# A change to a kernel

A Trainium2 kernel in raw Bass. Each change is traced through the code before it is run; then its result is given, and at the end why.

## The inputs

From the reference program:

~~~python
D_MODEL = 1024
BATCH = 1
SEQ = 512
DEPTH = 1
CHUNK = 64
HEAD_DIM = 64
SWA_Q_HEADS = 8
SWA_KV_HEADS = 2
SWA_WINDOW = 128
WINDOW_CHUNKS = SWA_WINDOW // CHUNK
SWA_BLOCK = 128
FOX_HEADS = 4
SB_HEADS = 4
ATTN_BLOCK = 128
MIX_HEADS = SWA_Q_HEADS + FOX_HEADS + SB_HEADS
MIX_WIDTH = MIX_HEADS * HEAD_DIM
A_Q = SWA_Q_HEADS * HEAD_DIM
A_KV = SWA_KV_HEADS * HEAD_DIM
B_W = FOX_HEADS * HEAD_DIM
C_W = SB_HEADS * HEAD_DIM
IN_SPLITS = (A_Q, A_KV, A_KV, B_W, B_W, B_W, FOX_HEADS, C_W, C_W, C_W)
IN_WIDTH = A_Q + 2 * A_KV + 3 * B_W + FOX_HEADS + 3 * C_W
N_EXPERTS = 32
TOP_K = 4
D_EXPERT = D_MODEL
SWIGLU_LIMIT = 7.0
SWIGLU_ALPHA = 1.702
EXPERT_BLOCK = 256
EPS = 1e-5
kernel_name = "hybrid_chunk_causal_swa_fox_stickbreak_moe"
_drawn_inputs = setup_inputs
def setup_inputs(seed: int = 0) -> dict:
    key = jax.random.key(seed)
    ks = jax.random.split(key, 20)
    nrm = lambda k, shape, s: jax.random.normal(k, shape, jnp.float32) * s
    d = D_MODEL
    return {
        "x": nrm(ks[0], (BATCH, SEQ, d), 1.0),
        "c": nrm(ks[1], (BATCH, d), 1.0),
        "norm1_gain": 1.0 + nrm(ks[2], (DEPTH, d), 0.05),
        "norm2_gain": 1.0 + nrm(ks[3], (DEPTH, d), 0.05),
        "ada_w": nrm(ks[4], (DEPTH, d, 6 * d), 0.5 * d ** -0.5),
        "ada_b": nrm(ks[5], (DEPTH, 6 * d), 0.02),
        "w_in": nrm(ks[6], (DEPTH, d, IN_WIDTH), d ** -0.5),
        "attn_sinks": nrm(ks[7], (DEPTH, SWA_Q_HEADS), 1.0),
        "forget_bias": 1.0 + nrm(ks[8], (DEPTH, FOX_HEADS), 0.5),
        "mix_out_gain": 1.0 + nrm(ks[9], (DEPTH, MIX_WIDTH), 0.05),
        "w_out": nrm(ks[10], (DEPTH, MIX_WIDTH, d), MIX_WIDTH ** -0.5),
        "router_w": nrm(ks[11], (DEPTH, d, N_EXPERTS), d ** -0.5),
        "router_b": nrm(ks[12], (DEPTH, N_EXPERTS), 0.01),
        "expert_w_gate_up": nrm(ks[13], (DEPTH, N_EXPERTS, d, 2 * D_EXPERT), d ** -0.5),
        "expert_b_gate_up": nrm(ks[14], (DEPTH, N_EXPERTS, 2 * D_EXPERT), 0.02),
        "expert_w_down": nrm(ks[15], (DEPTH, N_EXPERTS, D_EXPERT, d), D_EXPERT ** -0.5),
        "expert_b_down": nrm(ks[16], (DEPTH, N_EXPERTS, d), 0.02),
        "final_gain": 1.0 + nrm(ks[17], (d,), 0.05),
    }
def setup_inputs(seed=0):
    import zlib
    import numpy as np
    out = dict(_drawn_inputs(seed))
    spreads = {}
    factors = {'attn_sinks': 64.0,
     'mix_out_gain': 2.738,
     'router_b': 12.698,
     'expert_b_gate_up': 8.0,
     'expert_b_down': 21.518}
    for name, (base, spread) in spreads.items():
        noise = np.random.default_rng([zlib.crc32(name.encode()), seed]).standard_normal(out[name].shape)
        drawn = base * np.exp(spread * noise) if base else spread * noise
        out[name] = __import__('jax').numpy.asarray(drawn.astype(out[name].dtype))
    for name, factor in factors.items():
        out[name] = (out[name] * factor).astype(out[name].dtype)
    return out
~~~

## The kernel

This version passes the check below. Parts that the changes do not touch are left out, as marked.

~~~python
from contextlib import ExitStack
import concourse.bass as bass
from concourse import mybir
F32 = mybir.dt.float32
F32R = mybir.dt.float32r
I32 = mybir.dt.int32
U32 = mybir.dt.uint32
ALU = mybir.AluOpType
ACT = mybir.ActivationFunctionType
AX = mybir.AxisListType
P = 128
SEQ, D = 512, 1024
NT, NK = SEQ // P, D // P
HD = 64
CW = 512
SWA_Q, SWA_KV, FOX, SB = 8, 2, 4, 4
HEADS = SWA_Q + FOX + SB
NE, TOPK = 32, 4
MAX_PASSES = NE + (SEQ * TOPK - NE) // P
NP_TAB = MAX_PASSES + 1
AB = 3
LIMIT, ALPHA, EPS = 7.0, 1.702, 1e-5
NEG = -1e30
QSCALE = HD ** -0.5
SLOTS = 6
KQ = 2
SPLITS = 8
GU_CHUNKS, DN_CHUNKS = 2 * D // CW, D // CW
CHUNKS = GU_CHUNKS + DN_CHUNKS
UPC = NK // KQ
UNITS = CHUNKS * UPC
POOL_Q = 1
USEMS = 8
UTURNS = UNITS // USEMS
LEAD = 2
C_QA, C_KA, C_VA = 0, 512, 640
C_QF, C_KF, C_VF, C_FL = 768, 1024, 1280, 1536
C_QS, C_KS, C_VS = 1540, 1796, 2052
KB = 1024
def build_program(nc, x, c, norm1_gain, norm2_gain, ada_w, ada_b, w_in, attn_sinks, forget_bias,
                  mix_out_gain, w_out, router_w, router_b, w_gu, b_gu, w_dn, b_dn, final_gain, out):
    ctx = ExitStack()
    with ctx:
        base = (nc.sbuf_base + 31) // 32 * 32
        def at(name, shape, dt, offset):
            return nc.alloc_sbuf_tensor_at(name, shape, dt, offset=base + offset)
        ring = at("ring", [P, SLOTS, NK, CW], F32, 0)
        cursor = [96 * KB]
        def small(name, shape, dt):
            size = 4
            for s in shape[1:]:
                size *= s
            t = at(name, shape, dt, cursor[0])
            cursor[0] += (size + 31) // 32 * 32
            return t
# ... lines 56 to 76 left out
        R0 = 101 * KB
        R1, R2, R3, R4 = R0 + 16 * KB, R0 + 32 * KB, R0 + 48 * KB, R0 + 86 * KB
        x_in = at("x_in", [P, NT, D], F32, R0)
        o = at("o", [P, NT, D], F32, R0)
# ... lines 81 to 90 left out
        h2T = at("h2T", [P, NK, SEQ], F32, R2)
        qaT = at("qaT", [P, 4, SEQ], F32, R3)
        kaT = at("kaT", [P, SEQ], F32, R3 + 8 * KB)
        qfT = at("qfT", [P, 2, SEQ], F32, R3 + 10 * KB)
        kfT = at("kfT", [P, 2, SEQ], F32, R3 + 14 * KB)
        qsT = at("qsT", [P, 2, SEQ], F32, R3 + 18 * KB)
        ksT = at("ksT", [P, 2, SEQ], F32, R3 + 22 * KB)
        va = at("va", [P, NT, 2 * HD], F32, R3 + 26 * KB)
        va_mid = at("va_mid", [P, 3, 2 * HD], F32, R3 + 28 * KB)
        vs = at("vs", [P, NT, 4 * HD], F32, R3 + 29 * KB + 512)
        vf = at("vf", [P, NT, 4 * HD], F32, R3 + 33 * KB + 512)
        mod2 = at("mod2", [P, 4 * D], F32, R3)
        resid = at("resid", [P, NT, D], F32, R3 + 16 * KB)
        head_gain = at("head_gain", [P, NK], F32, R3 + 37 * KB + 512)
        square = at("square", [P, D], F32, R4 + 4 * KB)
        mod_row = at("mod_row", [1, 2, CW], F32, R4 + 12 * KB)
# ... lines 107 to 113 left out
        tri_strict = at("tri_strict", [P, P], F32, R4 + 18 * KB)
        low_strict = at("low_strict", [P, P], F32, R4 + 18 * KB + 512)
        causal_add = at("causal_add", [P, P], F32, R4 + 19 * KB)
        tail = R4 + 20 * KB
        flog = at("flog", [P, NT, FOX], F32, tail)
        fwork = at("fwork", [P, NT, FOX], F32, tail + 64)
        fbias = at("fbias", [P, FOX], F32, tail + 128)
        cumf_col = at("cumf_col", [P, NT, FOX], F32, tail + 160)
        mrow = at("mrow", [P, 40, 4], F32, tail + 224)
        tail2 = R3 + 37 * KB + 544
        sinkd = at("sinkd", [P, 8, 4], F32, tail2)
        lrow = at("lrow", [P, 8, 4], F32, tail2 + 128)
        lfox = at("lfox", [P, NT, FOX], F32, tail2 + 256)
        mtmp = at("mtmp", [P, 4], F32, tail2 + 320)
        c_col = at("c_col", [P, 4, NK], F32, tail2 + 352)
        assert base + tail + 864 <= nc.sbuf_usable_end
        osq = at("osq", [P, D], F32, R4 + 12 * KB)
        hss = at("hss", [P, NT, HEADS], F32, R4 + 19 * KB + 512)
        gain2 = at("gain2", [P, D], F32, R4 + 8 * KB)
        rw = at("rw", [P, NK, NE], F32, R3 + 32 * KB)
        rb = at("rb", [P, NE], F32, R3 + 33 * KB)
        logit = at("logit", [P, NT, NE], F32, R3 + 33 * KB + 128)
        top = at("top", [P, NT, 8], F32, R3 + 33 * KB + 640)
        topi = at("topi", [P, NT, 8], U32, R3 + 33 * KB + 768)
        topf = at("topf", [P, NT, TOPK], F32, R3 + 33 * KB + 896)
        hot = at("hot", [P, NT, TOPK, NE], F32, R3 + 34 * KB + 128)
        mask = at("mask", [P, NT, NE], F32, R3 + 36 * KB + 128)
        gates_e = at("gates_e", [P, NT, NE], F32, R3 + 36 * KB + 640)
        gsum = at("gsum", [P, NT, 2], F32, R3 + 37 * KB + 128)
        rest = R2
        hot_w = at("hot_w", [P, NT, TOPK, NE], F32, rest)
        count = at("count", [P, NE], F32, rest + 2 * KB)
        nblk = at("nblk", [P, 2, NE], F32, rest + 2 * KB + 128)
        pend = at("pend", [P, NE], F32, rest + 2 * KB + 384)
        start = at("start", [P, NE], F32, rest + 2 * KB + 640)
        from_pass = at("from_pass", [P, NE], F32, rest + 2 * KB + 768)
        over = at("over", [P, 2, NE], F32, rest + 3 * KB + 256)
        pass_col = at("pass_col", [P, 2], F32, rest + 3 * KB + 512)
        pass_diag = at("pass_diag", [P, 2, NP_TAB], F32, rest + 4 * KB)
        gT = at("gT", [NE, NT, P], F32, rest + 9 * KB + 256)
        bdn = at("bdn", [NE, D], F32, R1 + 8 * KB)
        bgu = at("bgu", [P, CW], F32, R1 + 12 * KB)
        m = [R0]
        def moe(name, shape, dt):
            size = 4
            for s in shape[1:]:
                size *= s
            t = at(name, shape, dt, m[0])
            m[0] += size
            return t
        w_hi = moe("w_hi", [P, SPLITS, KQ, CW], F32R)
        w_lo = moe("w_lo", [P, SPLITS, KQ, CW], F32R)
        aT_hi = moe("aT_hi", [P, NK, P], F32R)
        aT_lo = moe("aT_lo", [P, NK, P], F32R)
        glu = moe("glu", [P, 2, CW // 2], F32)
        lin = moe("lin", [P, 2, CW // 2], F32)
        sig = moe("sig", [P, 2, CW // 2], F32)
        act_out = moe("act_out", [P, 2, CW // 2], F32)
        y_row = moe("y_row", [P, D], F32)
        gate2_row = moe("gate2_row", [P, D], F32)
        x_rows = moe("x_rows", [P, D], F32)
        xT_hi = moe("xT_hi", [P, NK, P], F32R)
        xT_lo = moe("xT_lo", [P, NK, P], F32R)
        bgu_hi = moe("bgu_hi", [P, CW], F32R)
        bgu_lo = moe("bgu_lo", [P, CW], F32R)
        pick = moe("pick", [P, NT, P], F32)
        ids = moe("ids", [P, 8], I32)
        pass_slots = at("pass_slots", [P, P], F32, R0 - 512)
        pick_e = moe("pick_e", [P, P], F32R)
        assert base + m[0] <= nc.sbuf_usable_end, (base + m[0], nc.sbuf_usable_end)
        y_tok = ring
        res_f = at("res_f", [P, NT, D], F32, R2)
        gain_f = at("gain_f", [P, D], F32, R2 + 20 * KB)
        acc = at("acc", [P, NT, D], F32, R2 + 24 * KB)
        junk_f = at("junk_f", [P, D], F32, R2 + 40 * KB)
        bank = [ctx.enter_context(nc.psum_tensor(f"bank{i}", [P, 512], F32)) for i in range(8)]
        y_dram = nc.dram_tensor("y_slots", [SEQ * TOPK + P, D], F32, kind="Internal").ap()
        h2_dram = nc.dram_tensor("h2_rows", [SEQ, D], F32, kind="Internal").ap()
        res_dram = nc.dram_tensor("residual", [NT, P, D], F32, kind="Internal").ap()
        mod_dram = nc.dram_tensor("mod_row_dram", [1, 4 * D], F32, kind="Internal").ap()
        def sem(name):
            return ctx.enter_context(nc.semaphore(name))
# ... lines 196 to 218 left out
        bdn_ready = sem("bdn_ready")
        gt_done, gt_read, gb_done, resid_ready, res_stored, bgu_ready = (sem(n) for n in (
            "gt_done", "gt_read", "gb_done", "resid_ready", "res_stored", "bgu_ready"))
        split_hi = [sem(f"split_hi{i}") for i in range(USEMS)]
        split_lo = [sem(f"split_lo{i}") for i in range(USEMS)]
# ... lines 224 to 245 left out
        PROJ = [(0, "T", t * P, qaT[:, t, :], QSCALE) for t in range(4)]
# ... lines 247 to 249 left out
        QK_JOBS = len(PROJ)
# ... lines 251 to 254 left out
        SWA_JOBS = len(PROJ)
# ... lines 256 to 258 left out
        SB_JOBS = len(PROJ)
        PROJ += [(3, "V", (0, 256 + FOX, [n * P]), (vf[:, n, :], flog[:, n, :]), 1.0) for n in range(NT)]
        GATE_JOBS = len(PROJ)
# ... lines 262 to 268 left out
        JOBS_OF = {-1: list(range(QK_JOBS, SWA_JOBS))}
        for j in range(SWA_JOBS, len(PROJ)):
            JOBS_OF.setdefault(j - SWA_JOBS, []).append(j)
        def ada_chunk(i):
            return [(0, CW, ada_v[:, :, i * CW:(i + 1) * CW])]
        STREAM = [(ada_chunk(i), ada_done, i + 1) for i in range(4)]
# ... lines 275 to 292 left out
        OUT0 = len(STREAM)
        STREAM += [([(0, CW, wout_v[:, :, i * CW:(i + 1) * CW])], mix_done, 2 * NT) for i in range(2)]
        RING0 = SLOTS - 1
        def slot_at(g):
            return g % RING0
        def load_done(g, part):
            return heads_loaded if g == proj_chunk[0] and part < 2 else ring_loaded[slot_at(g)]
        loads = [0] * SLOTS
        ring_value = []
        for g, (parts, _, _) in enumerate(STREAM):
            loads[slot_at(g)] += sum(load_done(g, part) is ring_loaded[slot_at(g)] for part in range(len(parts)))
            ring_value.append(16 * loads[slot_at(g)])
        G0 = len(STREAM)
        EXPERT_SLOTS = [slot_at(G0), slot_at(G0 + 1), slot_at(G0 + 2), SLOTS - 1, slot_at(G0 + 3), slot_at(G0 + 4)]
        EXPERT_FREE = [STREAM[G0 - RING0 + i][1:] for i in range(3)] + [None] + [STREAM[G0 - RING0 + i][1:] for i in (3, 4)]
        def slot_of(ch):
            return EXPERT_SLOTS[ch]
        ADA_STEPS = [(m, k) for m in range(len(ada2_chunk)) for k in range(NK)]
        STEPS_TO = [min(min(3 * (j + 1), 24) + 4 * max(0, j - 9), len(ADA_STEPS)) for j in range(len(PROJ))]
        def ada_chunks_over(j):
            return STEPS_TO[j] // NK if j >= 0 else 0
        load0 = [loads[slot_of(ch)] + 1 for ch in range(CHUNKS)]
        def expert_chunk(e, ch):
            src, n = (w_gu, ch) if ch < GU_CHUNKS else (w_dn, ch - GU_CHUNKS)
            return src[0, bass.ds(e, 1)].rearrange("a (k p) n -> p (a k) n", p=P)[:, :, n * CW:(n + 1) * CW]
        ATT = [("swa", ch, 0) for ch in range(SEQ // HD)]
        SB0 = len(ATT)
        ATT += [("sb", n, h) for n in range(NT) for h in range(SB)]
        FOX0 = len(ATT)
        ATT += [("fox", n, h) for n in range(NT) for h in range(FOX)]
        NU = len(ATT)
        def tile_at(u, later):
            n, r = divmod(u - later - FOX0, FOX)
            return n if r == FOX - 1 and 0 <= n < NT else None
        def heads_bank(n, half):
            return bank[half] if n == NT - 1 else bank[6 + half]
        def mix_bank(n, half):
            return bank[2 + half] if n == NT - 1 else bank[6 + half]
        GB_BANKS = (4, 5, 0, 2, 3, 1)
        PT2 = SB0 + 10
        N_CONST = 19
        def turns(eng, p):
            return [eng.snap(p * UTURNS + (i + 1)) for i in range(UTURNS + 1)]
        def pt_bank(u):
            return bank[2] if u < PT2 else bank[2 + u % 2]
        block = ctx.enter_context(nc.Block())
        @block.sync
        def _(sp):
            for g, (parts, _, _) in enumerate(STREAM):
                s = slot_at(g)
                if g >= RING0:
                    sp.wait_ge(STREAM[g - RING0][1], STREAM[g - RING0][2])
                for part, (a, b, src) in enumerate(parts):
                    sp.dma_start(ring[:, s, :, a:b], src).then_inc(load_done(g, part), 16)
            for ch in range(CHUNKS):
                if EXPERT_FREE[ch] is None:
                    sp.wait_ge(pv_done, NU)
                else:
                    sp.wait_ge(EXPERT_FREE[ch][0], EXPERT_FREE[ch][1])
                sp.dma_start(ring[:, slot_of(ch)], expert_chunk(0, ch)).then_inc(ring_loaded[slot_of(ch)], 16)
            sp.wait_ge(tables_ready, 1)
            n_passes = sp.value_load(passes_i[0:1, 0:1], min_val=NE, max_val=MAX_PASSES)
            with sp.Fori(1, n_passes + 1) as p:
                e_now = sp.value_load(etab_i[0:1, bass.ds(p, 1)], min_val=0, max_val=NE - 1)
                e_before = sp.value_load(etab_i[0:1, bass.ds(p - 1, 1)], min_val=0, max_val=NE - 1)
                done = [sp.snap(p * UTURNS + (i + 1 - UTURNS)) for i in range(UTURNS)]
                before = {v: sp.snap(p * 16 + (v - 1) * 16) for v in sorted(set(load0))}
                with sp.If(e_now != e_before):
                    for ch in range(CHUNKS):
                        src = expert_chunk(e_now, ch)
                        for last in (UPC * ch + POOL_Q, UPC * ch + UPC - 1):
                            sp.wait_ge(split_lo[last % USEMS], done[last // USEMS])
                        sp.dma_start(ring[:, slot_of(ch)], src).then_inc(ring_loaded[slot_of(ch)], 16)
                with sp.Else():
                    for ch in range(CHUNKS):
                        sp.wait_ge(ring_loaded[slot_of(ch)], before[load0[ch]])
                        sp.sem_inc(ring_loaded[slot_of(ch)], 16)
                sp.nop()
        @block.gpsimd
        def _(pool):
# ... lines 373 to 415 left out
            def fetch_tokens():
                g.indirect_dma_start(
                    out=x_rows[:], out_offset=None, in_=h2_dram, in_offset=bass.IndirectOffsetOnAxis(ap=ids[:, 0:1], axis=0),
                    bounds_check=SEQ - 1, oob_is_err=True).then_inc(x_rows_got, 16)
            def split_low(j):
                ch, q = divmod(j, UPC)
                g.tensor_tensor(w_lo[:, j % SPLITS], ring[:, slot_of(ch), KQ * q:KQ * q + KQ, :],
                                w_hi[:, j % SPLITS].bitcast(F32), ALU.subtract).then_inc(split_lo[j % USEMS], 1)
# ... lines 424 to 427 left out
            for ch in range(LEAD):
                pool.wait_ge(split_hi[ch * UPC + POOL_Q], 1)
                split_low(ch * UPC + POOL_Q)
            n_passes = pool.value_load(passes_i[0:1, 0:1], min_val=NE, max_val=MAX_PASSES)
            pool.wait_ge(resid_ready, 2 * NT)
            pool.dma_start(gate2_row[:], mod_dram[:, 3 * D:4 * D].broadcast_to([P, D])).then_inc(y_stored, 16)
            pool.wait_ge(y_stored, 16)
            with pool.Fori(0, n_passes) as p:
# ... lines 436 to 441 left out
                for step in range(1, CHUNKS + 1):
                    ch = step - 1
                    if ch < GU_CHUNKS:
# ... lines 445 to 453 left out
                        if ch == 1:
                            fetch_tokens()
                    j = (step + LEAD - 1) * UPC + POOL_Q
                    pool.wait_ge(split_hi[j % USEMS], turn[j // USEMS])
                    split_low(j % UNITS)
                for hf in range(DN_CHUNKS):
                    pool.wait_ge(y_ready[hf], p2)
                    cs = slice(hf * CW, (hf + 1) * CW)
                    g.tensor_tensor(y_row[:, cs], y_row[:, cs], gate2_row[:, cs], ALU.mult).then_inc(y_scaled, 1)
                pool.wait_ge(y_scaled, scaled)
                pool.dma_start(y_at, y_row[:]).then_inc(y_stored, 16)
# ... lines 465 to 472 left out
        def _(sc):
            a = nc.scalar
            chain = [0]
            def link(ins):
                chain[0] += 1
                ins.then_inc(act_chain, 1)
                sc.wait_ge(act_chain, chain[0])
# ... lines 480 to 500 left out
            def x_transposed(n):
                for half in range(2):
                    sc.wait_ge(ht_done, 2 * n + half + 1)
                    a.copy(hT[:, 4 * half:4 * half + 4, n * P:(n + 1) * P],
                           bank[4 + 2 * (n % 2) + half][:].rearrange("p (k t) -> p k t", k=4)).then_inc(ht_read, 1)
# ... lines 506 to 510 left out
            def softplus():
                sc.wait_ge(fz_ready, 1)
                link(a.activation(fwork[:], flog[:], ACT.Abs))
                link(a.activation(fwork[:], fwork[:], ACT.Exp, scale=-1.0))
                a.activation(fwork[:], fwork[:], ACT.Ln, bias=1.0).then_inc(fl_ready, 1)
            def transposed(u):
                kind, n, _ = ATT[u]
                rows = HD if (kind, n) == ("swa", 0) else P
                cols = SEQ if kind == "swa" else (n + 1) * P
                sc.wait_ge(pt_done, u + 1)
                if u >= AB:
                    sc.wait_ge(pv_done, u - AB + 1)
                a.copy(probT[0:rows, u % AB, 0:cols], pt_bank(u)[0:rows, 0:cols]).then_inc(pt_read, 1)
            def outputs(u):
                kind, n, h = ATT[u]
                if kind == "swa" and n % 2 == 1:
                    sc.wait_ge(pv_done, u + 1)
                    a.copy(o[:, n // 2, 0:512], bank[4 + (n // 2) % 2][:]).then_inc(o_read_a, 1)
                if kind == "sb" and h == SB - 1:
                    sc.wait_ge(pv_done, u + 1)
                    a.copy(o[:, n, 768:1024], bank[4 + n % 2][:, 0:256]).then_inc(o_read_a, 1)
            def head_sqrt(n):
                sc.wait_ge(hss_ready, n + 1)
                a.activation(hss[:, n, :], hss[:, n, :], ACT.Sqrt).then_inc(hstd_ready, 1)
            def mixed(n, half):
                sc.wait_ge(mix_done, 2 * n + half + 1)
                a.copy(o[:, n, half * CW:(half + 1) * CW], mix_bank(n, half)[:]).then_inc(mix_read, 1)
            def late_loads():
                sc.wait_ge(score_done, NU)
                sc.wait_ge(row_stored, 16 * len(ada2_chunk))
                sc.dma_start(mod2[:], mod_dram.broadcast_to([P, 4 * D])).then_inc(late_got, 16)
                sc.dma_start(rw[:], router_w[0].rearrange("(k p) e -> p k e", p=P)).then_inc(late_got, 16)
                sc.dma_start(rb[:], router_b.broadcast_to([P, NE])).then_inc(late_got, 16)
                sc.dma_start(gain2[:], norm2_gain.broadcast_to([P, D])).then_inc(late_got, 16)
                sc.dma_start(resid[:], xv).then_inc(x_again, 16)
                sc.dma_start(bdn[:], b_dn[0]).then_inc(bdn_got, 16)
                for n in range(4):
                    sc.dma_start(bgu[32 * n:32 * n + 32, :], b_gu[0, :, n * CW:(n + 1) * CW]).then_inc(bgu_got, 16)
# ... lines 549 to 590 left out
            def h2_out(n):
                sc.wait_ge(h2_ready, n + 1)
                sc.dma_start(h2_dram[n * P:(n + 1) * P, :], h2_row[:, n]).then_inc(h2_stored, 16)
                for half in range(2):
                    sc.wait_ge(h2t_done, 2 * n + half + 1)
                    a.copy(h2T[:, 4 * half:4 * half + 4, n * P:(n + 1) * P],
                           bank[4 + 2 * (n % 2) + half][:].rearrange("p (k t) -> p k t", k=4)).then_inc(h2t_read, 1)
            def square_sum(n):
                sc.wait_ge(x2_ready, n + 1)
                if n >= 1:
                    sc.wait_ge(ssq_ready, NT + n)
                a.activation(osq[:], resid[:, n], ACT.Square, accum_out=ssq[:, n:n + 1]).then_inc(ssq_ready, 1)
                sc.wait_ge(var_ready, 2 + n)
                a.activation(rstd[:, n:n + 1], ssq[:, 4 + n:5 + n], ACT.Sqrt).then_inc(std_ready, 1)
            for half in range(2):
                mixed(2, half)
            square_sum(0)
            square_sum(1)
            h2_out(0)
            square_sum(2)
            for half in range(2):
                mixed(3, half)
            h2_out(1)
            square_sum(3)
            h2_out(2)
            h2_out(3)
            sc.wait_ge(gate_z, 1)
            a.activation(gate[:], gate[:], ACT.Exp).then_inc(gate_e, 1)
            a.activation(warm[:], ident[:, 0:8], ACT.Sigmoid)
            def split_high(j):
                ch, q = divmod(j, UPC)
                a.copy(w_hi[:, j % SPLITS], ring[:, slot_of(ch), KQ * q:KQ * q + KQ, :]).then_inc(split_hi[j % USEMS], 1)
            def tokens_high(value):
                sc.wait_ge(xt_done, value)
                a.copy(xT_hi[:, 0:4], bank[6][:].rearrange("p (k t) -> p k t", k=4))
                a.copy(xT_hi[:, 4:8], bank[7][:].rearrange("p (k t) -> p k t", k=4)).then_inc(xt_hi_ready, 1)
            def act_high(ch, p1, p2):
                sc.wait_ge(at_done[ch], p2 if ch >= 2 else p1)
                half = bank[4 + ch % 2][:, 0:256].rearrange("p (k t) -> p k t", k=2)
                a.copy(aT_hi[:, 2 * ch:2 * ch + 2], half).then_inc(at_hi_ready[ch], 1)
            for hf in range(DN_CHUNKS):
                sc.sem_inc(y_ready[hf], 1)
            sc.wait_ge(h2_stored, 16 * NT)
            sc.wait_ge(router_done, 1)
            sc.wait_ge(ring_loaded[slot_of(0)], 16 * load0[0])
            for j in range(UPC):
                split_high(j)
            tokens_high(1)
            sc.wait_ge(resid_ready, 2 * NT)
            sc.wait_ge(bgu_ready, 1)
            sc.dma_start(res_dram.rearrange("n p d -> p n d"), resid[:]).then_inc(res_stored, 16)
            sc.wait_ge(ring_loaded[slot_of(1)], 16 * load0[1])
            for j in range(UPC, LEAD * UPC):
                split_high(j)
            n_passes = sc.value_load(passes_i[0:1, 0:1], min_val=NE, max_val=MAX_PASSES)
            with sc.Fori(0, n_passes) as p:
                p1, p2 = sc.snap(p + 1), sc.snap(p + 2)
                nth = [sc.snap(p * GU_CHUNKS + (ch + 1)) for ch in range(GU_CHUNKS)]
                turn = turns(sc, p)
                stored = sc.snap(p * 16 + 16)
                loaded = {v: sc.snap(p * 16 + 16 * v) for v in sorted(set(load0[LEAD:]) | {v + 1 for v in load0[:LEAD]})}
                for ch in range(1, CHUNKS + 1):
                    cc = (ch + LEAD - 1) % CHUNKS
                    if ch <= GU_CHUNKS:
                        sc.wait_ge(glu_ready, nth[ch - 1])
                        a.activation(sig[:, (ch - 1) % 2], glu[:, (ch - 1) % 2], ACT.Sigmoid,
                                     scale=ALPHA).then_inc(sig_ready, 1)
                    sc.wait_ge(ring_loaded[slot_of(cc)], loaded[load0[cc] + (ch + LEAD - 1) // CHUNKS])
                    for q in range(UPC):
                        j = (ch + LEAD - 1) * UPC + q
                        sc.wait_ge(unit_used[j % USEMS], turn[j // USEMS])
                        split_high(cc * UPC + q)
                        if ch <= GU_CHUNKS and q == 1:
                            act_high(ch - 1, p1, p2)
                        if ch == GU_CHUNKS + 1 and q == 1:
                            tokens_high(p2)
                    if ch == GU_CHUNKS + 1:
                        sc.wait_ge(y_stored, stored)
                    if ch > GU_CHUNKS:
                        hf = ch - GU_CHUNKS - 1
                        used = ch * UPC - 1
                        sc.wait_ge(unit_used[used % USEMS], turn[used // USEMS + 1])
                        a.copy(y_row[:, hf * CW:(hf + 1) * CW], bank[2 + hf][:]).then_inc(y_ready[hf], 1)
            stored = sc.snap(n_passes * 16 + 16)
            split_past = sc.snap(n_passes * UTURNS + 1)
            for j in range(USEMS):
                sc.wait_ge(split_lo[j], split_past)
            sc.wait_ge(y_stored, stored)
            sc.sem_inc(experts_over, 1)
            sc.dma_start(res_f[:], res_dram.rearrange("n p d -> p n d")).then_inc(fin_got, 16)
            sc.dma_start(gain_f[:], final_gain.rearrange("(a d) -> a d", a=1).broadcast_to([P, D])).then_inc(fin_got, 16)
            for n in range(NT):
                sc.wait_ge(acc_step, TOPK * (n + 1))
                if n >= 1:
# ... lines 685 to 693 left out
        def _(ve):
            v = nc.vector
            chain = [0]
            def link(ins):
                chain[0] += 1
                ins.then_inc(dve_chain, 1)
                ve.wait_ge(dve_chain, chain[0])
            def wide(ap, n, m):
                return ap.unsqueeze(2).broadcast_to([P, n, m])
            ve.wait_ge(c_sig, 1)
            link(v.tensor_tensor(c_col[:, 2, :], c_col[:, 0, :], c_col[:, 1, :], ALU.mult))
            def ada_first(i):
                acc_i = ada_acc[:, i % 2]
                ve.wait_ge(ring_loaded[slot_at(i)], ring_value[i])
                if i >= 2:
                    ve.wait_ge(ada_summed, i - 1)
                link(v.tensor_scalar(acc_i, ring[:, slot_at(i), 0, :], c_col[:, 2, 0:1], None, ALU.mult))
                for k in range(1, NK):
                    ins = v.scalar_tensor_tensor(acc_i, ring[:, slot_at(i), k, :], c_col[:, 2, k:k + 1], acc_i, ALU.mult, ALU.add)
                    if k < NK - 1:
                        link(ins)
                ins.then_inc(ada_done, 1)
# ... lines 716 to 753 left out
            def ada_row(m):
                ve.wait_ge(sum_done, m + 1)
                ve.wait_ge(bias_got[m % 2], 16 * (m // 2 + 1))
                v.tensor_tensor(mod_row[:, m % 2], bank[3][0:1, :], mod_row[:, m % 2], ALU.add).then_inc(row_ready, 1)
# ... lines 758 to 790 left out
            def repeat_head(h):
                v.tensor_copy(lfb[:, h % 2], wide(flog[:, :, h], NT, P)).then_inc(lfb_ready, 1)
# ... lines 793 to 795 left out
            def swa_normalize(u):
                n, b = ATT[u][1], u % AB
                first = HD if n == 0 else 0
                ve.wait_ge(exp_ready, 5 * (u + 1))
                link(v.tensor_tensor(lrow[:, n, :], lrow[:, n, :], sinkd[:, n, :], ALU.add))
                link(v.reciprocal(lrow[:, n, :], lrow[:, n, :]))
                if u >= AB:
                    ve.wait_ge(pt_done, u - AB + 1)
                v.tensor_tensor(prob[:, b].rearrange("p (t j) -> p t j", t=4)[:, :, first:],
                                soft[:, b].rearrange("p (t j) -> p t j", t=4)[:, :, first:],
                                wide(lrow[:, n, :], 4, P - first), ALU.mult).then_inc(swa_ready, 1)
            def head_norm(n):
                ve.wait_ge(hstd_ready, n + 1)
                link(v.reciprocal(hss[:, n, :], hss[:, n, :]))
                on = o[:, n].rearrange("p (h d) -> p h d", h=HEADS)
                v.tensor_tensor(on, on, wide(hss[:, n, :], HEADS, HD), ALU.mult).then_inc(o_norm, 1)
            def heads_transposed(n):
                for half in range(2):
                    ve.wait_ge(ot_done, 2 * n + half + 1)
                    v.tensor_tensor(oT[:, 4 * half:4 * half + 4, n * P:(n + 1) * P],
                                    heads_bank(n, half)[:].rearrange("p (k t) -> p k t", k=4),
                                    wide(head_gain[:, 4 * half:4 * half + 4], 4, P), ALU.mult).then_inc(ot_read, 1)
# ... lines 818 to 830 left out
            for u, (kind, n, h) in enumerate(ATT):
                b, cols = u % AB, (n + 1) * P
                diag = slice(n * P, (n + 1) * P)
                if kind == "swa":
                    first = HD if n == 0 else 0
# ... lines 836 to 886 left out
            for n in range(NT):
                ve.wait_ge(mix_read, 2 * n + 2)
                link(v.tensor_tensor(o[:, n], o[:, n], gate1, ALU.mult))
                v.tensor_tensor(resid[:, n], resid[:, n], o[:, n], ALU.add).then_inc(x2_ready, 1)
                ve.wait_ge(ssq_ready, NT + n + 1)
                v.tensor_scalar(ssq[:, 4 + n:5 + n], ssq[:, n:n + 1], 1.0 / D, EPS, ALU.mult, ALU.add).then_inc(var_ready, 1)
                ve.wait_ge(std_ready, 2 + n)
                link(v.reciprocal(rstd[:, n:n + 1], rstd[:, n:n + 1]))
                link(v.scalar_tensor_tensor(h2_row[:, n], resid[:, n], rstd[:, n:n + 1], scale2, ALU.mult, ALU.mult))
                v.tensor_tensor(h2_row[:, n], h2_row[:, n], shift2, ALU.add).then_inc(h2_ready, 1)
            def make_pick(dest_col):
                v.tensor_tensor(pick[:], pass_slots[:].unsqueeze(1).broadcast_to([P, NT, P]),
                                dest_col.broadcast_to([P, NT, P]), ALU.is_equal).then_inc(pick_ready, 1)
            def token_ids(value):
                ve.wait_ge(ids_done, value)
                v.tensor_copy(ids[:, 0:1], bank[7][:, 0:1]).then_inc(ids_ready, 1)
# ... lines 903 to 922 left out
            link(v.tensor_reduce(gsum[:, :, 0], gate[:], AX.X, ALU.add))
            link(v.reciprocal(gsum[:, :, 1], gsum[:, :, 0]))
            link(v.tensor_tensor(gate[:], gate[:], gsum[:, :, 1:2].broadcast_to([P, NT, TOPK]), ALU.mult))
            for n in range(NT):
                link(v.tensor_tensor(hot_w[:, n], hot[:, n], wide(gate[:, n, :], TOPK, NE), ALU.mult))
            v.tensor_reduce(gates_e[:], hot_w[:].rearrange("p n k e -> p n e k"), AX.X, ALU.add).then_inc(gates_ready, 1)
            ve.wait_ge(rank_done, 1)
            link(v.tensor_copy(count[:], bank[2][:, 0:NE]))
            ve.wait_ge(gt_done, 1)
            v.tensor_copy(gT[:].rearrange("e n t -> e (n t)"), bank[3][0:NE, :]).then_inc(gt_read, 1)
            link(v.tensor_scalar(nblk[:, 0, :], count[:], float(P), 1.0, ALU.is_gt, ALU.add))
            link(v.scalar_tensor_tensor(nblk[:, 1, :], count[:], 2.0 * P, nblk[:, 0, :], ALU.is_gt, ALU.add))
            link(v.scalar_tensor_tensor(nblk[:, 0, :], count[:], 3.0 * P, nblk[:, 1, :], ALU.is_gt, ALU.add))
            link(v.tensor_tensor_scan(pend[:], ones[:, 0:NE], nblk[:, 0, :], 0.0, ALU.mult, ALU.add))
            link(v.tensor_tensor_scan(start[:], ones[:, 0:NE], count[:], 0.0, ALU.mult, ALU.add))
            link(v.tensor_tensor(start[:], start[:], count[:], ALU.subtract))
            link(v.tensor_tensor(dest[:], start[:].unsqueeze(1).broadcast_to([P, NT, NE]),
                                 bank[1][:, 0:NT * NE].rearrange("p (n e) -> p n e", n=NT), ALU.add))
            link(v.scalar_tensor_tensor(dest[:], dest[:], 1.0, mask[:], ALU.add, ALU.mult))
            link(v.tensor_scalar(dest[:], dest[:], -1.0, None, ALU.add))
            link(v.tensor_copy(pass_slots[:], slot_iota[:]))
            make_pick(dest[:, :, 0:1])
            link(v.tensor_scalar(over[:, 0, :], pend[:], tok_id[:, 0:1], None, ALU.is_le))
            link(v.scalar_tensor_tensor(from_pass[:], nblk[:, 0, :], -float(P), count[:], ALU.mult, ALU.add))
            link(v.tensor_tensor(over[:, 1, :], over[:, 0, :], from_pass[:], ALU.mult))
            link(v.tensor_reduce(pass_col[:], over[:], AX.X, ALU.add))
            v.tensor_tensor(pass_diag[:], ident[:, 0:NP_TAB].unsqueeze(1).broadcast_to([P, 2, NP_TAB]),
                            wide(pass_col[:], 2, NP_TAB), ALU.mult).then_inc(tab_ready, 1)
            for n in range(NT):
                link(v.tensor_tensor(hot_w[:, n], hot[:, n], dest[:, n, :].unsqueeze(1).broadcast_to([P, TOPK, NE]), ALU.mult))
            token_ids(1)
            link(v.tensor_reduce(my_slot[:], hot_w[:], AX.X, ALU.add))
            link(v.tensor_copy(my_slot_i[:], my_slot[:]))
            ve.wait_ge(tab_done, 1)
            link(v.tensor_scalar(etab[:], bank[6][:, 0:NP_TAB], float(NE - 1), None, ALU.min))
            link(v.tensor_copy(etab_i[:], etab[:]))
            link(v.scalar_tensor_tensor(ybase[:], iota_p[:], float(P), bank[6][:, NP_TAB:2 * NP_TAB], ALU.mult, ALU.add))
            link(v.tensor_copy(ybase_i[:], ybase[:]))
            v.tensor_copy(passes_i[:], pend[:, NE - 1:NE]).then_inc(tables_ready, 1)
            for n in range(NT):
                for half in range(2):
                    i = 2 * n + half
                    cs = slice(half * CW, (half + 1) * CW)
                    ve.wait_ge(gb_done, i + 1)
                    v.tensor_tensor(resid[:, n, cs], resid[:, n, cs], bank[GB_BANKS[i % 6]][:], ALU.add).then_inc(resid_ready, 1)
            def split_low(j):
                ch, q = divmod(j, UPC)
                v.tensor_tensor(w_lo[:, j % SPLITS], ring[:, slot_of(ch), KQ * q:KQ * q + KQ, :],
                                w_hi[:, j % SPLITS].bitcast(F32), ALU.subtract).then_inc(split_lo[j % USEMS], 1)
            def tokens_low(value):
                ve.wait_ge(xt_hi_ready, value)
                for half in range(2):
                    low = v.tensor_tensor(xT_lo[:, 4 * half:4 * half + 4], bank[6 + half][:].rearrange("p (k t) -> p k t", k=4),
                                          xT_hi[:, 4 * half:4 * half + 4].bitcast(F32), ALU.subtract)
                low.then_inc(xt_lo_ready, 1)
            def act_low(ch, p1):
                ve.wait_ge(at_hi_ready[ch], p1)
                half = bank[4 + ch % 2][:, 0:256].rearrange("p (k t) -> p k t", k=2)
                v.tensor_tensor(aT_lo[:, 2 * ch:2 * ch + 2], half, aT_hi[:, 2 * ch:2 * ch + 2].bitcast(F32),
                                ALU.subtract).then_inc(at_lo_ready[ch], 1)
            n_passes = ve.value_load(passes_i[0:1, 0:1], min_val=NE, max_val=MAX_PASSES)
            ve.sem_inc(lin_ready[2], 1)
            ve.sem_inc(lin_ready[3], 1)
            ve.sem_inc(act_ready[2], 1)
            ve.sem_inc(act_ready[3], 1)
            for i in range(USEMS):
                ve.sem_inc(unit_used[i], 1)
            for ch in (2, 3):
                ve.sem_inc(at_lo_ready[ch], 1)
            v.tensor_scalar(pick_e[:], expert_of_row[:], 0.0, None, ALU.is_equal).then_inc(pick_e_ready, 1)
            tokens_low(1)
            for j in range(LEAD * UPC):
                if j % UPC != POOL_Q:
                    ve.wait_ge(split_hi[j], 1)
                    split_low(j)
            ve.wait_ge(res_stored, 16)
            with ve.Fori(0, n_passes) as p:
                p1, p2 = ve.snap(p + 1), ve.snap(p + 2)
                turn = turns(ve, p)
                e_next = ve.value_load(etab_i[0:1, bass.ds(p1, 1)], min_val=0, max_val=NE - 1)
                ve.wait_ge(ids_done, p1)
                v.tensor_scalar(pass_slots[:], slot_iota[:], ybase[:, bass.ds(p1, 1)], None, ALU.add).then_inc(pick_step, 1)
                ve.wait_ge(pick_step, p1)
                make_pick(dest[:, :, bass.ds(e_next, 1)])
                for ch in range(1, CHUNKS + 1):
                    cc = (ch + LEAD - 1) % CHUNKS
                    if ch <= GU_CHUNKS:
                        c0, used = ch - 1, ch * UPC - 1
                        gu = bank[c0 % 2][:].rearrange("p (f two) -> p f two", two=2)
                        ve.wait_ge(unit_used[used % USEMS], turn[used // USEMS + 1])
                        ve.wait_ge(act_ready[(c0 + 2) % 4], p1)
                        v.tensor_scalar(glu[:, c0 % 2], gu[:, :, 0], LIMIT, None, ALU.min).then_inc(glu_ready, 1)
                        v.tensor_scalar(lin[:, c0 % 2], gu[:, :, 1], 1.0 - LIMIT, 1.0 + LIMIT, ALU.max, ALU.min).then_inc(lin_ready[c0], 1)
                    for q in range(UPC):
                        j = (ch + LEAD - 1) * UPC + q
                        if q != POOL_Q:
                            ve.wait_ge(split_hi[j % USEMS], turn[j // USEMS])
                            split_low(cc * UPC + q)
                        if ch <= GU_CHUNKS and q == 1:
                            act_low(ch - 1, p1)
                        if ch == GU_CHUNKS + 1 and q == 1:
                            tokens_low(p2)
                    if ch == 1:
                        token_ids(p2)
                    if ch == GU_CHUNKS:
                        v.tensor_scalar(pick_e[:], expert_of_row[:], etab[:, bass.ds(p1, 1)], None, ALU.is_equal).then_inc(pick_e_ready, 1)
            ve.wait_ge(fin_got, 32)
            def final_norm(n):
                ve.wait_ge(fin_ss, n + 1)
                v.tensor_scalar(ssq[:, 4 + n:5 + n], ssq[:, n:n + 1], 1.0 / D, EPS, ALU.mult, ALU.add).then_inc(fin_var, 1)
                ve.wait_ge(fin_std, n + 1)
                link(v.reciprocal(rstd[:, n:n + 1], rstd[:, n:n + 1]))
                v.scalar_tensor_tensor(acc[:, n], acc[:, n], rstd[:, n:n + 1], gain_f[:], ALU.mult, ALU.mult).then_inc(fin_ready, 1)
            for n in range(NT):
                rows = ring[:, n].rearrange("p a b -> p (a b)")
# ... lines 1038 to 1047 left out
        def _(pe):
            t = nc.tensor
            def ada_columns(i):
                pe.wait_ge(ada_done, i + 1)
                for q in range(CW // P):
                    col = i * (CW // P) + q
                    mm = t.matmul(bank[0][:, col:col + 1], ada_acc[:, i % 2, q * P:(q + 1) * P], ones[:, 0:1], start=True, stop=True)
                mm.then_inc(ada_summed, 1)
# ... lines 1056 to 1070 left out
            def ada_sum(m):
                pe.wait_ge(acc_ready, m + 1)
                if m >= 1:
                    pe.wait_ge(row_ready, m)
                t.matmul(bank[3][0:1, :], ones[:, 0:1], ada_acc[:, m % 2], start=True, stop=True).then_inc(sum_done, 1)
# ... lines 1076 to 1114 left out
            def scores(u):
# ... lines 1116 to 1124 left out
                if kind == "swa":
                    k0 = 0 if n == 0 else (n - 1) * HD
                    for tt in range(4):
                        for a in range(2):
                            half = slice(HD * a, HD * a + HD)
                            first = HD if n == 0 else 0
                            mm = t.matmul(dst[half, tt * P + first:(tt + 1) * P], qaT[half, tt, n * HD:(n + 1) * HD],
                                          kaT[half, k0:(n + 1) * HD], start=True, stop=True)
                else:
                    q, kk = (qfT, kfT) if kind == "fox" else (qsT, ksT)
                    half = slice(HD * (h % 2), HD * (h % 2) + HD)
                    mm = t.matmul(dst[:, 0:(n + 1) * P], q[half, h // 2, n * P:(n + 1) * P], kk[half, h // 2, 0:(n + 1) * P],
                                  start=True, stop=True)
# ... lines 1138 to 1193 left out
            def transpose_heads(n):
                pe.wait_ge(o_norm, n + 1)
                if n == NT - 1:
                    pe.wait_ge(score_read, NU)
                elif n >= 1:
                    pe.wait_ge(mix_read, 2 * n)
                for half in range(2):
                    for k in range(4):
                        kk = 4 * half + k
                        mm = t.transpose(heads_bank(n, half)[:, k * P:(k + 1) * P], o[:, n, kk * P:(kk + 1) * P], ident[:])
                    mm.then_inc(ot_done, 1)
            def mix(n, half):
                g = OUT0 + half
                pe.wait_ge(ring_loaded[slot_at(g)], ring_value[g])
                pe.wait_ge(ot_read, 2 * n + 2)
                if n == NT - 1:
                    pe.wait_ge(pt_read, NU)
                for k in range(NK):
                    mm = t.matmul(mix_bank(n, half)[:], oT[:, k, n * P:(n + 1) * P], ring[:, slot_at(g), k, :],
                                  start=(k == 0), stop=(k == NK - 1))
                mm.then_inc(mix_done, 1)
# ... lines 1215 to 1245 left out
            def router(n):
                pe.wait_ge(h2t_read, 2 * n + 2)
                for k in range(NK):
                    mm = t.matmul(bank[0][:, n * NE:(n + 1) * NE], h2T[:, k, n * P:(n + 1) * P], rw[:, k, :],
                                  start=(k == 0), stop=(k == NK - 1))
                if n == NT - 1:
                    mm.then_inc(router_done, 1)
# ... lines 1253 to 1276 left out
            def token_numbers():
                for n in range(NT):
                    mm = t.matmul(bank[7][:, 0:1], pick[:, n, :], tok_id[:, n:n + 1], start=(n == 0), stop=(n == NT - 1))
                mm.then_inc(ids_done, 1)
            def transpose_tokens():
                for k in range(NK):
                    mm = t.transpose(bank[6 + k // 4][:, (k % 4) * P:(k % 4 + 1) * P], x_rows[:, k * P:(k + 1) * P], ident[:])
                mm.then_inc(xt_done, 1)
            def unit(dst, hi, lo, j, turn, first):
                pe.wait_ge(split_lo[j % USEMS], turn[j // USEMS])
                ch, q = divmod(j, UPC)
                for kk in range(KQ):
                    k = KQ * q + kk
                    w1, w2 = w_hi[:, j % SPLITS, kk, :], w_lo[:, j % SPLITS, kk, :]
                    t.matmul(dst[:], hi[:, k, :], w1, start=(first and k == 0), stop=False)
                    t.matmul(dst[:], hi[:, k, :], w2, start=False, stop=False)
                    mm = t.matmul(dst[:], lo[:, k, :], w1, start=False, stop=(k == NK - 1))
                mm.then_inc(unit_used[j % USEMS], 1)
            def act_transpose(ch, value):
                pe.wait_ge(act_ready[ch], value)
                pe.wait_ge(at_lo_ready[(ch + 2) % 4], pass_value[0])
                for m in range(2):
                    mm = t.transpose(bank[4 + ch % 2][:, m * P:(m + 1) * P],
                                     act_out[:, ch % 2, m * P:(m + 1) * P], ident[:])
                mm.then_inc(at_done[ch], 1)
            for ch in (2, 3):
                pe.sem_inc(at_done[ch], 1)
            def gated_bias(i):
                n, half = divmod(i, 2)
                if i >= 6:
                    pe.wait_ge(resid_ready, i - 5)
                t.matmul(bank[GB_BANKS[i % 6]][:], gT[:, n, :], bdn[:, half * CW:(half + 1) * CW], start=True, stop=True).then_inc(gb_done, 1)
            pe.wait_ge(gt_read, 1)
            pe.wait_ge(bdn_ready, 1)
            for i in range(3):
                gated_bias(i)
            pe.wait_ge(pick_ready, 1)
            token_numbers()
            pe.wait_ge(tab_ready, 1)
            t.matmul(bank[6][:, 0:2 * NP_TAB], ones[:], pass_diag[:].rearrange("p a b -> p (a b)"),
                     start=True, stop=True).then_inc(tab_done, 1)
            for i in range(3, 6):
                gated_bias(i)
            pe.wait_ge(ids_ready, 1)
            pe.wait_ge(tables_ready, 1)
            pe.wait_ge(x_rows_got, 16)
            transpose_tokens()
            pe.wait_ge(bgu_ready, 1)
            for i in range(6, 2 * NT):
                gated_bias(i)
            pe.wait_ge(resid_ready, 2 * NT)
            n_passes = pe.value_load(passes_i[0:1, 0:1], min_val=NE, max_val=MAX_PASSES)
            pass_value = [None]
            with pe.Fori(0, n_passes) as p:
                p1, p2 = pe.snap(p + 1), pe.snap(p + 2)
                turn = turns(pe, p)
                pass_value[0] = p1
                rows_got = pe.snap(p * 16 + 32)
                pe.wait_ge(xt_lo_ready, p1)
                pe.wait_ge(pick_e_ready, p1)
                for ch in range(GU_CHUNKS):
                    dst = bank[ch % 2]
                    rows = slice(NE * ch, NE * ch + NE)
                    pe.wait_ge(lin_ready[(ch + 2) % 4], p1)
                    t.matmul(dst[:], pick_e[rows, :], bgu_hi[rows, :], start=True, stop=False)
                    t.matmul(dst[:], pick_e[rows, :], bgu_lo[rows, :], start=False, stop=False)
                    for q in range(UPC):
                        unit(dst, xT_hi, xT_lo, ch * UPC + q, turn, False)
                        if ch >= 1 and q == 1:
                            act_transpose(ch - 1, p2 if ch - 1 >= 2 else p1)
                        if ch == 0 and q == 3:
                            pe.wait_ge(pick_ready, p2)
                            token_numbers()
                for hf in range(DN_CHUNKS):
                    pe.wait_ge(y_ready[hf], p1)
                    for q in range(UPC):
                        if hf == 0:
                            pe.wait_ge(at_lo_ready[q], p2 if q >= 2 else p1)
                        unit(bank[2 + hf], aT_hi, aT_lo, (GU_CHUNKS + hf) * UPC + q, turn, True)
                        if hf == 0 and q == 1:
                            act_transpose(3, p2)
                        if hf == 0 and q == 3:
                            pe.wait_ge(ids_ready, p2)
                            pe.wait_ge(x_rows_got, rows_got)
                            transpose_tokens()
_INS = ['x', 'c', 'norm1_gain', 'norm2_gain', 'ada_w', 'ada_b', 'w_in', 'attn_sinks', 'forget_bias', 'mix_out_gain',
        'w_out', 'router_w', 'router_b', 'expert_w_gate_up', 'expert_b_gate_up', 'expert_w_down', 'expert_b_down',
        'final_gain']
def kernel(**inputs):
    import numpy as _np
# ... lines 1367 to 1371 left out
    for name in _INS:
        a = _np.ascontiguousarray(inputs[name])
        arrays[f"in_{name}_dram"] = a
        args.append(nc.dram_tensor(f"in_{name}_dram", a.shape, _mybir.dt.from_np(a.dtype), kind="ExternalInput").ap())
    args.append(nc.dram_tensor("out_0_dram", (1, SEQ, D), _mybir.dt.float32, kind="ExternalOutput").ap())
# ... lines 1377 to 1380 left out
~~~

## The check

Each version is built for the chip and then run in the instruction-level simulator with its race detector on. The run must end, and the outputs must be finite and agree with the reference within bounds. A version can fail by a data race, a semaphore race, a deadlock, NaN or inf, wrong values, a read of memory that it has not written, or a refusal by the build. The simulator fills memory that was never written with NaN and refuses most reads of bytes that still belong to an earlier tile.

## Change 1, to the kernel above

~~~diff
--- before.py
+++ after.py
@@ -150,7 +150,7 @@
         over = at("over", [P, 2, NE], F32, rest + 3 * KB + 256)
         pass_col = at("pass_col", [P, 2], F32, rest + 3 * KB + 512)
         pass_diag = at("pass_diag", [P, 2, NP_TAB], F32, rest + 4 * KB)
-        gT = at("gT", [NE, NT, P], F32, rest + 9 * KB + 256)
+        gT = at("gT", [NE, NT, P], F32, R3 + 32 * KB)
         bdn = at("bdn", [NE, D], F32, R1 + 8 * KB)
         bgu = at("bgu", [P, CW], F32, R1 + 12 * KB)
         m = [R0]
@@ -329,6 +329,7 @@
         def mix_bank(n, half):
             return bank[2 + half] if n == NT - 1 else bank[6 + half]
         GB_BANKS = (4, 5, 0, 2, 3, 1)
+        GB_FIRST = 2 * (NT - 1)
         PT2 = SB0 + 10
         N_CONST = 19
         def turns(eng, p):
@@ -636,12 +637,17 @@
             for j in range(UPC):
                 split_high(j)
             tokens_high(1)
-            sc.wait_ge(resid_ready, 2 * NT)
+            res_v = res_dram.rearrange("n p d -> p n d")
+            sc.wait_ge(resid_ready, GB_FIRST)
+            sc.dma_start(res_v[:, 0:NT - 1], resid[:, 0:NT - 1]).then_inc(res_stored, 16)
             sc.wait_ge(bgu_ready, 1)
-            sc.dma_start(res_dram.rearrange("n p d -> p n d"), resid[:]).then_inc(res_stored, 16)
             sc.wait_ge(ring_loaded[slot_of(1)], 16 * load0[1])
             for j in range(UPC, LEAD * UPC):
+                if j == UPC + 2:
+                    sc.wait_ge(gb_done, 2 * NT)
                 split_high(j)
+            sc.wait_ge(resid_ready, 2 * NT)
+            sc.dma_start(res_v[:, NT - 1], resid[:, NT - 1]).then_inc(res_stored, 16)
             n_passes = sc.value_load(passes_i[0:1, 0:1], min_val=NE, max_val=MAX_PASSES)
             with sc.Fori(0, n_passes) as p:
                 p1, p2 = sc.snap(p + 1), sc.snap(p + 2)
@@ -959,12 +965,13 @@
             link(v.scalar_tensor_tensor(ybase[:], iota_p[:], float(P), bank[6][:, NP_TAB:2 * NP_TAB], ALU.mult, ALU.add))
             link(v.tensor_copy(ybase_i[:], ybase[:]))
             v.tensor_copy(passes_i[:], pend[:, NE - 1:NE]).then_inc(tables_ready, 1)
-            for n in range(NT):
-                for half in range(2):
-                    i = 2 * n + half
-                    cs = slice(half * CW, (half + 1) * CW)
-                    ve.wait_ge(gb_done, i + 1)
-                    v.tensor_tensor(resid[:, n, cs], resid[:, n, cs], bank[GB_BANKS[i % 6]][:], ALU.add).then_inc(resid_ready, 1)
+            def add_gated_bias(i):
+                n, half = divmod(i, 2)
+                cs = slice(half * CW, (half + 1) * CW)
+                ve.wait_ge(gb_done, i + 1)
+                v.tensor_tensor(resid[:, n, cs], resid[:, n, cs], bank[GB_BANKS[i % 6]][:], ALU.add).then_inc(resid_ready, 1)
+            for i in range(GB_FIRST):
+                add_gated_bias(i)
             def split_low(j):
                 ch, q = divmod(j, UPC)
                 v.tensor_tensor(w_lo[:, j % SPLITS], ring[:, slot_of(ch), KQ * q:KQ * q + KQ, :],
@@ -992,10 +999,13 @@
             v.tensor_scalar(pick_e[:], expert_of_row[:], 0.0, None, ALU.is_equal).then_inc(pick_e_ready, 1)
             tokens_low(1)
             for j in range(LEAD * UPC):
+                if j == UPC:
+                    for i in range(GB_FIRST, 2 * NT):
+                        add_gated_bias(i)
                 if j % UPC != POOL_Q:
                     ve.wait_ge(split_hi[j], 1)
                     split_low(j)
-            ve.wait_ge(res_stored, 16)
+            ve.wait_ge(res_stored, 32)
             with ve.Fori(0, n_passes) as p:
                 p1, p2 = ve.snap(p + 1), ve.snap(p + 2)
                 turn = turns(ve, p)
@@ -1315,16 +1325,16 @@
             pe.wait_ge(tab_ready, 1)
             t.matmul(bank[6][:, 0:2 * NP_TAB], ones[:], pass_diag[:].rearrange("p a b -> p (a b)"),
                      start=True, stop=True).then_inc(tab_done, 1)
-            for i in range(3, 6):
+            for i in range(3, 5):
                 gated_bias(i)
             pe.wait_ge(ids_ready, 1)
             pe.wait_ge(tables_ready, 1)
             pe.wait_ge(x_rows_got, 16)
             transpose_tokens()
             pe.wait_ge(bgu_ready, 1)
-            for i in range(6, 2 * NT):
+            for i in range(5, 2 * NT):
                 gated_bias(i)
-            pe.wait_ge(resid_ready, 2 * NT)
+            pe.wait_ge(resid_ready, GB_FIRST)
             n_passes = pe.value_load(passes_i[0:1, 0:1], min_val=NE, max_val=MAX_PASSES)
             pass_value = [None]
             with pe.Fori(0, n_passes) as p:
~~~

### Trace

1. Diff, hunk by hunk.
 - `gT` moves from R2 + 9 KB + 256 to R3 + 32 KB; shape [32, 4, 128] is unchanged.
 - New constant `GB_FIRST = 2 * (NT - 1)` = 6.
 - Scalar: waits `resid_ready` 6, stores resid blocks 0..2 (`res_stored` +16), runs splits 4 and 5, waits `gb_done` 8 before split 6, then waits `resid_ready` 8 and stores block 3 (+16).
 - Vector: the bias adds become `add_gated_bias(i)`; 0..5 stay in place.
 - Vector: adds 6 and 7 run at `j == UPC`, and the wait becomes `res_stored` 32.
 - PE: gated bias 5 moves after `transpose_tokens`; the wait before the loop becomes `resid_ready` 6.

2. New bytes of `gT`. R3 = R0 + 48 KB, so `gT` holds R0 + 80 KB to R0 + 82 KB (4·128·4 = 2048 bytes) on partitions 0..31. `resid` is R3 + 16 KB for 16 KB, ending exactly at R3 + 32 KB, so no overlap there. Below R3 + 34 KB also lie the old `vs` and `vf`, `rw` (32–33 KB), `rb`, `logit`, `top`, `topi` and `topf` (ending at 33 KB + 960). `hot` starts at 34 KB + 128, clear.

3. Does the `gT` write clobber something still needed? The writer is `v.tensor_copy(gT[:]...)` after `ve.wait_ge(rank_done, 1)` and `gt_done`. The PE reads of `rw` are the router matmuls. `mm.then_inc(router_done, 1)` follows the last; the Trainium skill states that matmuls complete in program order, and `gates_e`, which feeds the gate transposes, derives from the router's logits. After the copy, vector uses `hot`, `dest`, `mask`, `count` and `nblk`, none of them in that 2 KB. The middle of the top-k code is left out; no printed line reads `topf` or `logit` later.

4. The MoE layout over the new `gT`: `w_hi` is R0..+32 KB, `w_lo` +32..64, `aT_hi` +64, `aT_lo` +68, `glu` +72, `lin` +74, `sig` +76, `act_out` +78, `y_row` +80..84, `gate2_row` +84..88. So `gT` shares bytes with `y_row`. The first `y_row` write is scalar's copy of `bank[2 + hf]`, after `sc.wait_ge(unit_used[used % USEMS], turn[used // USEMS + 1])`, which a down-projection matmul meets. PE issues that after all eight gated biases, so `y_row` cannot hurt `gT`.

5. Why `gT` had to move: the old place lies in `w_lo` unit 2 (R2 + 8..12 KB). Vector now writes units 0, 2 and 3 before adds 6 and 7, while PE may still read `gT` for biases 6 and 7. At the new address those writes miss it.

6. What else lies under `w_lo` units 0, 2, 3? `hot_w`, `count`, `nblk`, `pend` and the old `h2T`. Vector's reads of them end before `tables_ready`; PE's router reads precede. `pass_diag` is under unit 1, which pool writes; that order does not involve the changed lines.

7. `bdn` is R1 + 8..12 KB = R0 + 24..28 KB, which is `w_hi` unit 6. Scalar formerly reached unit 6 after `resid_ready` 8. Is it now early? `if j == UPC + 2: sc.wait_ge(gb_done, 2 * NT)` fires at j = 6, and `gb_done` 8 means PE has finished reading `bdn` and `gT`. Units 4 and 5 occupy R1..R1 + 8 KB, outside `bdn`. Unit 7 covers `bgu` (R1 + 12..14 KB), and `bgu_ready` is waited on before it.

8. Pool's `split_low(5)` now can start after only `resid_ready` 6. `w_lo` unit 5 is R3 + 4..8 KB, old `mod2`. Vector's reads of gate1, scale2 and shift2 precede its adds. PE passed `bdn_ready` before bias 0, so whatever prepares `bdn` has ended as well. Vector's own units 4, 6 and 7 come after adds 6 and 7.

9. PSUM banks. Biases 0..7 use 4, 5, 0, 2, 3, 1, 4, 5. Bias 6 waits `resid_ready` 1 and bias 7 waits 2, so adds 0 and 1 have left banks 4 and 5. Bias 5 writes bank 1, whose earlier reader (`dest`) is ahead of `tables_ready`, now waited on before it. PE enters the loop at `resid_ready` 6, so adds 0..5 are over: bank 0 (add 2) and bank 1 (add 5) are free for gate chunks 0 and 1.

10. Adds 6 and 7 still read banks 4 and 5 while PE is in the loop. First PE write there is `act_transpose(0)`, which needs `act_ready[0]` ≥ 1; only entries 2 and 3 are pre-credited by vector. Entry 0 depends on `glu_ready` from vector's loop, which follows both adds on vector and their increments. Could pool credit it earlier? Its activation lines are left out, but its data needs `sig`, itself gated by `glu_ready`. Token numbers into bank 7 wait for `pick_ready` 2, again from vector's loop.

11. `resid` under loop buffers: blocks 0..3 are `aT_hi`, `aT_lo`, `glu`+`lin`, `sig`+`act_out`. Vector waits `res_stored` 32 before its first `glu` write. Two DMAs share the semaphore, where the skill warns about partial counts; 32 is the total of both, so it cannot be met before both have landed. Scalar's `sig` waits `glu_ready`, so it inherits this; `act_out` and `aT_hi` follow in the chain. The first store reads blocks 0..2 while vector adds into block 3, disjoint bytes; the second follows `resid_ready` 8.

12. Deadlock check. Vector adds 0..5 need `gb_done` 6; PE bias 5 needs `ids_ready`, `tables_ready` (both incremented before the adds), `x_rows_got` and `bgu_ready`. Earlier, the same vector loop needed biases 6 and 7 behind these same waits, so neither signal can depend on adds 6 and 7; whether one depends on adds 0..5 is excluded too, since add 6 followed them in order only after PE had passed both waits, and bias 6 itself fed that loop. Could a hidden line wait on `resid_ready` 6 first? Previously that would pass with `gb_done` 6, now it would hang; pool's printed `resid_ready` wait stands later, and no printed line produces `bgu_ready` behind one.

13. Rest of the cycle: vector units 0, 2, 3 need `split_hi` 0, 2, 3, which scalar gives before its `resid_ready` wait. Adds 6, 7 need PE biases 6, 7, which need `resid_ready` 2. Scalar's split 6 needs `gb_done` 8, and its later `resid_ready` 8 needs those adds, which need nothing more from scalar. Vector's units 6 and 7 then proceed, and scalar's second store ends the `res_stored` wait. Pool's `resid_ready` 8 is met likewise.

14. Shapes: `res_v[:, 0:3]` is [128, 3, 1024] against `resid[:, 0:3]`; `res_v[:, 3]` is [128, 1024] on both sides. The reload into `res_f` follows the loop, which follows `res_stored` 32.

15. Weighing: no fault found. The riskiest new access is PE reading `bdn` and `gT` for biases 6 and 7 beside the started splits; it is closed by `sc.wait_ge(gb_done, 2 * NT)` and by the new address of `gT`. The residue is hidden producers of `bgu_ready` and hidden readers of the router scratch. The version should pass.

Verdict before the run: it passes the check (chance of passing: 88 in 100).

### Result

The version passed the check.

## Why change 1 passed

A near version failed with a data race:

~~~text
RaceCondition: Single-core race (core 0)
WRITE(w_hi_142) without proper synchronization with prior op READ(bdn_140) which is PE instruction #856, but this WRITE is only synchronized with PE instructions through #855.
Prior Instruction I-3587 :  PE Matmult wait:S[resid_ready]>=1 out=[dt.float32@bank4_set:[[512, 128], [1, 512]]] in=[dt.float32@bdn_140_set:[[1024, 32], [1, 512]], dt.float32@gT_139_set+384:[[512, 32], [1, 128]]] start_tensor_calc=True stop_tensor_calc=True tile_size=(32, 128) tile_position=(0, 0)  update:S[gb_done]++1
[cut]
~~~

From that version to this one:

~~~diff
--- before.py
+++ after.py
@@ -151,5 +151,5 @@
         pass_col = at("pass_col", [P, 2], F32, rest + 3 * KB + 512)
         pass_diag = at("pass_diag", [P, 2, NP_TAB], F32, rest + 4 * KB)
-        gT = at("gT", [NE, NT, P], F32, rest + 9 * KB + 256)
+        gT = at("gT", [NE, NT, P], F32, R3 + 32 * KB)
         bdn = at("bdn", [NE, D], F32, R1 + 8 * KB)
         bgu = at("bgu", [P, CW], F32, R1 + 12 * KB)
@@ -644,4 +644,6 @@
             sc.wait_ge(ring_loaded[slot_of(1)], 16 * load0[1])
             for j in range(UPC, LEAD * UPC):
+                if j == UPC + 2:
+                    sc.wait_ge(gb_done, 2 * NT)
                 split_high(j)
             sc.wait_ge(resid_ready, 2 * NT)
~~~

The change lets operand splits begin while `gated_bias(6)` and `gated_bias(7)` may not yet have read their inputs, so those inputs must survive.

`bdn` at `R1 + 8 * KB` is R0 + 24 KB to R0 + 28 KB, exactly `w_hi` unit 6. Scalar now passes `sc.wait_ge(resid_ready, GB_FIRST)` with 6 adds done, which covers biases 0 to 5 only. `sc.wait_ge(gb_done, 2 * NT)` before split 6 covers all eight. The near version lacks that line. Its message names the write to `w_hi_142`, ordered only through PE #855, against PE #856 reading `bdn_140`. The `resid_ready` wait of 1, bank 4 and the gT offset 384 identify #856 as bias 6. The passing kernel before the change was protected by scalar's `sc.wait_ge(resid_ready, 2 * NT)` ahead of splits 4 to 7.

The other differing line moves `gT` off R2 + 9 KB + 256, which lies in `w_lo` unit 2. Vector writes that unit before adds 6 and 7, so a second race there was likely (not run by itself). At `R3 + 32 * KB` the bytes belong to the later `y_row`, first written after a down-projection unit that PE issues after every bias.

The rule is that an overwrite must be ordered after the last read. The overlap and the waits come from the code, the race from the message.

On a chip. No chip run of this version is shown, and a pass in the simulator leaves that open.

The trace in hindsight. The forecast was right. Step 7 decided it (`bdn` under `w_hi` unit 6, closed by `gb_done` 8), with step 5 for `gT`; the near version's message confirms step 7.

Step 12 is false where it says a dependency on adds 0..5 "is excluded too": before the change biases 3 to 5 preceded the PE wait on `bgu_ready`, so adds 0 to 5 could finish first and that signal could have depended on them. The step's own later sentence admits it. The pass settles that no such cycle exists.

Steps 3, 8, 10 and 12 rested partly on left-out lines: the place of `dest`, how `bdn` is prepared, who increments `act_ready`, and the producer of `bgu_ready`. The run reported no fault there. Step 6's list is incomplete: `start`, `from_pass`, `over` and `pass_col` also lie under `w_lo` unit 0, but vector's reads of them too come before `tables_ready`, so its conclusion stands.

To carry over. When a wait on a whole series of results is lowered to an earlier count, list each buffer the remaining members still read and check every write it now lets start against that buffer's address range.
